# A change to a kernel

A Trainium2 kernel in Tile. Each change is traced through the code before it is run; then its result is given, and at the end why.

## The inputs

From the reference program:

~~~python
D_MODEL = 1024
BATCH = 1
SEQ = 256
DEPTH = 2
MLA_HEADS = 8
MLA_NOPE = 64
MLA_ROPE = 32
MLA_V = 64
MLA_Q_RANK = 256
MLA_KV_RANK = 128
Q_BLOCK = 128
CONV_CH = 512
CONV_WIDTH = 31
RET_HEADS = 4
RET_DK = 128
RET_DV = 256
RET_CHUNK = 128
FFN_HIDDEN = -(-8 * D_MODEL // (3 * 256)) * 256
N_BRANCH = 3
ROPE_BASE = 10000.0
EPS = 1e-6
IN_SPLITS = (MLA_Q_RANK, MLA_KV_RANK, MLA_ROPE, 2 * CONV_CH,
             RET_HEADS * RET_DK, RET_HEADS * RET_DK, RET_HEADS * RET_DV, RET_HEADS * RET_DV,
             N_BRANCH * D_MODEL)
IN_COLS = (MLA_Q_RANK + MLA_KV_RANK + MLA_ROPE + 2 * CONV_CH + 2 * RET_HEADS * RET_DK
           + 2 * RET_HEADS * RET_DV + N_BRANCH * D_MODEL)
kernel_name = "hybrid_mla_conformer_retention_encoder"
~~~

The reference program's inputs, by name, type and shape:

~~~text
x: float32 [1, 256, 1024]
positions: int32 [1, 256]
ln_mix_pre: float32 [2, 1024]
ln_mix_post: float32 [2, 1024]
ln_ffn_pre: float32 [2, 1024]
ln_ffn_post: float32 [2, 1024]
w_in: float32 [2, 1024, 7584]
mla_q_norm: float32 [2, 256]
mla_w_uq: float32 [2, 256, 768]
mla_kv_norm: float32 [2, 128]
mla_w_ukv: float32 [2, 128, 1024]
mla_w_o: float32 [2, 512, 1024]
conv_w_dw: float32 [2, 31, 512]
conv_b_dw: float32 [2, 512]
conv_ln_g: float32 [2, 512]
conv_ln_b: float32 [2, 512]
conv_w_pw: float32 [2, 512, 1024]
ret_decay_logits: float32 [2, 2, 4]
ret_gn_g: float32 [2, 1024]
ret_w_o: float32 [2, 1024, 1024]
w_out: float32 [2, 1024, 1024]
ffn_w_gate: float32 [2, 1024, 2816]
ffn_w_up: float32 [2, 1024, 2816]
ffn_w_down: float32 [2, 2816, 1024]
~~~

## The kernel

This version passes the check below.

~~~python
from contextlib import ExitStack
import concourse.bass as bass
import concourse.tile as tile
from concourse import mybir
from concourse.masks import make_identity
from concourse._compat import with_exitstack
F32 = mybir.dt.float32
F32R = mybir.dt.float32r
BF16 = mybir.dt.bfloat16
I32 = mybir.dt.int32
AF = mybir.ActivationFunctionType
ALU = mybir.AluOpType
AX = mybir.AxisListType
P = 128
D = 1024
SEQ = 256
NB = SEQ // P
DEPTH = 2
KT = D // P
LAG = 5
N_BRANCH = 3
VD = 7
NOPS = 0
TAPS = 1
NHI = 8
NLO = 8
NRAW = 4
WARM = 10
FFN = 2816
FT = FFN // P
EPS = 1e-6
MH, NOPE, ROPE, MV = 8, 64, 32, 64
QK = NOPE + ROPE
QR, KVR = 256, 128
RH, DK, DV = 4, 128, 256
CH, CW = 512, 31
PADW = SEQ + CW - 1
C_A = 0
C_CONV = QR + KVR + ROPE
C_RQ = C_CONV + 2 * CH
C_RK = C_RQ + RH * DK
C_RV = C_RK + RH * DK
C_RG = C_RV + RH * DV
C_GATE = C_RG + RH * DV
INV2PI = 0.15915494309189535
MAGIC = 12582912.0
PI = 3.1415925
TWO_PI_1 = 6.28125
TWO_PI_2 = 0.00193500518798828125
TWO_PI_3 = 3.0199159819567e-07
@with_exitstack
def tile_hybrid_encoder(
    ctx: ExitStack,
    tc: tile.TileContext,
    x: bass.AP,
    positions: bass.AP,
    ln_mix_pre: bass.AP,
    ln_mix_post: bass.AP,
    ln_ffn_pre: bass.AP,
    ln_ffn_post: bass.AP,
    w_in: bass.AP,
    mla_q_norm: bass.AP,
    mla_w_uq: bass.AP,
    mla_kv_norm: bass.AP,
    mla_w_ukv: bass.AP,
    mla_w_o: bass.AP,
    conv_w_dw: bass.AP,
    conv_b_dw: bass.AP,
    conv_ln_g: bass.AP,
    conv_ln_b: bass.AP,
    conv_w_pw: bass.AP,
    ret_decay_logits: bass.AP,
    ret_gn_g: bass.AP,
    ret_w_o: bass.AP,
    w_out: bass.AP,
    ffn_w_gate: bass.AP,
    ffn_w_up: bass.AP,
    ffn_w_down: bass.AP,
    inv_col: bass.AP,
    inv_row: bass.AP,
    rel: bass.AP,
    out: bass.AP,
):
    nc = tc.nc
    V, S, G, T = nc.vector, nc.scalar, nc.gpsimd, nc.tensor
    cst = ctx.enter_context(tc.tile_pool(name="cst", bufs=1))
    wp = ctx.enter_context(tc.tile_pool(name="wp", bufs=8))
    act = ctx.enter_context(tc.tile_pool(name="act", bufs=1))
    sm = ctx.enter_context(tc.tile_pool(name="sm", bufs=5))
    pacc = ctx.enter_context(tc.tile_pool(name="pacc", bufs=4, space=bass.MemoryType.PSUM))
    ptp = ctx.enter_context(tc.tile_pool(name="ptp", bufs=4, space=bass.MemoryType.PSUM))
    def big(name, dt=F32):
        return act.tile([P, 2048], dt, tag="big", name=name, bufs=8)
    def mid(name):
        return act.tile([P, 1024], F32, tag="mid", name=name, bufs=7)
    def half(name):
        return act.tile([P, 512], F32, tag="half", name=name, bufs=7)
    def acc():
        return pacc.tile([P, 512], F32, tag="acc", name="acc")
    def tp():
        return ptp.tile([P, 512], F32, tag="tp", name="tp")
    xs = cst.tile([P, NB, D], F32, tag="xs", name="xs")
    grow1 = mid("grow1")
    nc.sync.dma_start(grow1[0:1, :], ln_mix_pre[0:1, :])
    nc.sync.dma_start(xs[:, 0, :], x[0, 0:P, :])
    ones = cst.tile([1, P], F32, tag="ones", name="ones")
    V.memset(ones, 1.0)
    warm = act.tile([P, 512], BF16, tag="half", name="warm", bufs=7)
    G.memset(warm, 0.0)
    pw = tp()
    gfirst = [acc() for _ in range(2)]
    for i in range(WARM):
        T.matmul(pw, warm[:, :P], warm, start=True, stop=True)
        if i == 3:
            for c in range(2):
                T.matmul(gfirst[c], ones, grow1[0:1, c * 512:(c + 1) * 512], start=True, stop=True)
    ident = cst.tile([P, P], F32, tag="ident", name="ident")
    make_identity(nc, ident)
    nhalf = cst.tile([P, 8], F32, tag="nhalf", name="nhalf")
    G.memset(nhalf, -0.5)
    def rsqrt_eps(out_ap, var_ap):
        G.tensor_scalar(out_ap, var_ap, EPS, None, op0=ALU.add)
        G.tensor_tensor(out_ap, out_ap, nhalf[:, 0:out_ap.shape[-1]], op=ALU.pow)
    def rsqrt_sum(rs, ss):
        G.tensor_scalar(rs, ss[:, 1:2], ss[:, 0:1], EPS, op0=ALU.add, op1=ALU.add)
        G.tensor_tensor(rs, rs, nhalf[:, 0:1], op=ALU.pow)
    vec_steps = []
    pe_steps = []
    def nop():
        pass
    def drain(q, n=None):
        n = len(q) if n is None else min(n, len(q))
        for _ in range(n):
            q.pop(0)()
    def hi_tile():
        return wp.tile([P, 1024], F32R, tag="whi", name="whi", bufs=NHI)
    def lo_tile():
        return wp.tile([P, 1024], F32R, tag="wlo", name="wlo", bufs=NLO)
    def wraw(src, k, c):
        raw = wp.tile([P, 1024], F32, tag="raw", name="raw", bufs=NRAW)
        nc.sync.dma_start(raw[:, :k * c].rearrange("p (k c) -> p k c", k=k),
                          src.rearrange("(k p) c -> p k c", p=P))
        return raw
    def wunit(src, k, c):
        n = k * c
        raw = wraw(src, k, c)[:, :n]
        hi = hi_tile()[:, :n]
        S.copy(hi, raw)
        lo = lo_tile()[:, :n]
        V.tensor_sub(lo, raw, hi.bitcast(F32))
        drain(vec_steps, TAPS)
        return tuple(t.rearrange("p (k c) -> p k c", k=k) for t in (hi, lo))
    def split(hi, lo, src):
        S.copy(hi, src)
        V.tensor_sub(lo, src, hi.bitcast(F32))
    def mm3(o, lh, ll, rh, rl, start, stop):
        T.matmul(o, lh, rh, start=start, stop=False)
        T.matmul(o, lh, rl, start=False, stop=False)
        T.matmul(o, ll, rh, start=False, stop=stop)
    def tok_mm(o, a, b, k0, unit, k, first, last):
        ah, al = a
        wh, wl = unit
        for i in range(k):
            sl = slice(b * P, (b + 1) * P)
            mm3(o, ah[:, k0 + i, sl], al[:, k0 + i, sl], wh[:, i, :], wl[:, i, :],
                first and i == 0, last and i == k - 1)
    def tok_group(w, col, c, a, evac):
        units = [wunit(w[2 * i * P:(2 * i + 2) * P, col:col + c], 2, c) for i in range(4)]
        banks = [acc() for _ in range(NB)]
        for i in range(4):
            for b in range(NB):
                tok_mm(banks[b][:, :c], a, b, 2 * i, units[i], 2, i == 0, i == 3)
            if i == 3:
                for b in range(NB):
                    evac(b, banks[b])
            drain(pe_steps, 1)
    def feat_group(w, col, a, nk, evac):
        ah, al = a
        units = [wunit(w[k0 * P:(k0 + 4) * P, col:col + 256], 4, 256) for k0 in range(0, nk, 4)]
        ps = acc()
        pv = ps.rearrange("p (j n) -> p j n", j=2)
        for j in range(2):
            for k in range(nk):
                wh, wl = units[k // 4]
                js = slice(j * P, (j + 1) * P)
                mm3(pv[:, j, :], wh[:, k % 4, js], wl[:, k % 4, js], ah[:, k, :], al[:, k, :],
                    k == 0, k == nk - 1)
            if j == 1:
                evac(ps)
            if j == 1 or nk == KT:
                drain(pe_steps, 1)
    def gain_tile(src):
        t = mid("gain")
        nc.sync.dma_start(t, src.partition_broadcast(P))
        return t
    def halves():
        return [slice(c * 512, (c + 1) * 512) for c in range(2)]
    def new_hT():
        return tuple(big(n, F32R).rearrange("p (k n) -> p k n", k=KT) for n in ("hTh", "hTl"))
    def pre_norm(b, hn, ss, gain, hT):
        rs = sm.tile([P, 1], F32, tag="rs", name="rs")
        rsqrt_sum(rs, ss)
        for c, cs in enumerate(halves()):
            V.scalar_tensor_tensor(hn[:, cs], xs[:, b, cs], rs, gain[c], op0=ALU.mult, op1=ALU.mult)
        def transposes():
            for c in range(2):
                ps = tp()
                for j in range(4):
                    T.transpose(ps[:, j * P:(j + 1) * P], hn[:, (4 * c + j) * P:(4 * c + j + 1) * P], ident)
                pv = ps.rearrange("p (j n) -> p j n", j=4)
                split(hT[0][:, 4 * c:4 * c + 4, b * P:(b + 1) * P],
                      hT[1][:, 4 * c:4 * c + 4, b * P:(b + 1) * P], pv)
        return transposes
    def first_norm(b, gain, hT):
        hn = mid("hn")
        ss = sm.tile([P, 2], F32, tag="ss2", name="ss2")
        S.activation(hn[:, :512], xs[:, b, :512], AF.Square, scale=1.0 / 32.0, accum_out=ss[:, 0:1])
        V.scalar_tensor_tensor(hn[:, 512:], xs[:, b, 512:], 1.0 / D, xs[:, b, 512:],
                               op0=ALU.mult, op1=ALU.mult, accum_out=ss[:, 1:2])
        pre_norm(b, hn, ss, gain, hT)()
    def boundary(b, banks, gpost, gpre, hT):
        fg = mid("fg")
        ss = sm.tile([P, 2], F32, tag="ss2", name="ss2")
        rs = sm.tile([P, 1], F32, tag="rs", name="rs")
        for c, cs in enumerate(halves()):
            jk = half("junk")
            S.activation(jk, banks[c], AF.Square, scale=1.0 / 32.0, accum_out=ss[:, c:c + 1])
            V.tensor_tensor(fg[:, cs], banks[c], gpost[:, cs], op=ALU.mult)
        rsqrt_sum(rs, ss)
        if hT is not None:
            hn = mid("hn")
            s2 = sm.tile([P, 2], F32, tag="ss2", name="ss2")
        for c, cs in enumerate(halves()):
            V.scalar_tensor_tensor(xs[:, b, cs], fg[:, cs], rs, xs[:, b, cs], op0=ALU.mult, op1=ALU.add)
            if hT is not None:
                S.activation(hn[:, cs], xs[:, b, cs], AF.Square, scale=1.0 / 32.0, accum_out=s2[:, c:c + 1])
            else:
                nc.sync.dma_start(out[0, b * P:(b + 1) * P, cs], xs[:, b, cs])
        return None if hT is None else pre_norm(b, hn, s2, [gpre[:, cs] for cs in halves()], hT)
    HR = ROPE // 2
    NA = SEQ + NB * HR
    cosT = cst.tile([P, NA], F32, tag="cosT", name="cosT")
    sinT = cst.tile([P, NA], F32, tag="sinT", name="sinT")
    cosr = cosT[:, SEQ:].rearrange("p (b n) -> p b n", b=NB)
    sinr = sinT[:, SEQ:].rearrange("p (b n) -> p b n", b=NB)
    cosq = cst.tile([P, NB, HR], F32, tag="cosq", name="cosq")
    sinq = cst.tile([P, NB, HR], F32, tag="sinq", name="sinq")
    lg = cst.tile([P, DEPTH * 2 * RH], F32, tag="lg", name="lg")
    relt = cst.tile([P, 512], F32, tag="relt", name="relt")
    kpad = cst.tile([P, NB, QK], F32, tag="kpad", name="kpad")
    G.memset(kpad, 0.0)
    def setup_tables():
        pos_i = cst.tile([P, NB], I32, tag="posi", name="pos_i")
        nc.sync.dma_start(pos_i, positions.rearrange("o (b p) -> p (o b)", p=P),
                          allow_slow_non_contiguous=True)
        pos_r = act.tile([P, 512], I32, tag="half", name="pos_r", bufs=7)[:, :SEQ]
        nc.sync.dma_start(pos_r, positions[0].partition_broadcast(P))
        inv = half("inv")[:, :HR + 1]
        nc.sync.dma_start(inv[:, :1], inv_col)
        nc.sync.dma_start(inv[:, 1:], inv_row.partition_broadcast(P))
        lgt = half("lgt")
        n = DEPTH * 2 * RH
        xl = lgt[:, 0:n]
        nc.sync.dma_start(xl, ret_decay_logits.rearrange("l t h -> (l t h)").partition_broadcast(P))
        nc.sync.dma_start(relt, rel)
        pos = sm.tile([P, NB], F32, tag="pos", name="pos", bufs=1)
        V.tensor_copy(pos, pos_i)
        av = half("ang")[:, :NA]
        tv = half("tmp")[:, :NA]
        V.tensor_copy(av[:, :SEQ], pos_r)
        V.tensor_scalar(av[:, :SEQ], av[:, :SEQ], inv[:, 0:1], None, op0=ALU.mult)
        for b in range(NB):
            V.tensor_scalar(av[:, SEQ + b * HR:SEQ + (b + 1) * HR], inv[:, 1:], pos[:, b:b + 1], None, op0=ALU.mult)
        for dst, shift, off in ((sinT, 0.0, 0.0), (cosT, 0.25, 1.5707963267948966)):
            V.tensor_scalar(tv, av, INV2PI, shift, op0=ALU.mult, op1=ALU.add)
            V.tensor_scalar(tv, tv, MAGIC, None, op0=ALU.add)
            V.tensor_scalar(tv, tv, MAGIC, None, op0=ALU.subtract)
            V.scalar_tensor_tensor(dst, tv, -TWO_PI_1, av, op0=ALU.mult, op1=ALU.add)
            V.scalar_tensor_tensor(dst, tv, -TWO_PI_2, dst, op0=ALU.mult, op1=ALU.add)
            V.scalar_tensor_tensor(dst, tv, -TWO_PI_3, dst, op0=ALU.mult, op1=ALU.add)
            if off:
                V.tensor_scalar(dst, dst, off, None, op0=ALU.add)
            V.tensor_scalar(dst, dst, PI, -PI, op0=ALU.min, op1=ALU.max)
            S.activation(dst, dst, AF.Sin)
        sc = float(QK) ** -0.5
        V.tensor_scalar(cosq, cosr, sc, None, op0=ALU.mult)
        V.tensor_scalar(sinq, sinr, sc, None, op0=ALU.mult)
        u = lgt[:, 16:32]
        s = lgt[:, 32:48]
        s2 = lgt[:, 48:64]
        q = lgt[:, 64:80]
        V.tensor_scalar(u, xl, -1.0, None, op0=ALU.mult)
        V.tensor_tensor(u, u, xl, op=ALU.min)
        S.activation(u, u, AF.Exp)
        V.tensor_scalar(s, u, 2.0, None, op0=ALU.add)
        V.reciprocal(s, s)
        V.tensor_tensor(s, s, u, op=ALU.mult)
        V.tensor_tensor(s2, s, s, op=ALU.mult)
        V.tensor_scalar(q, s2, 1.0 / 17.0, 1.0 / 15.0, op0=ALU.mult, op1=ALU.add)
        for d in (13.0, 11.0, 9.0, 7.0, 5.0, 3.0, 1.0):
            V.tensor_tensor(q, q, s2, op=ALU.mult)
            V.tensor_scalar(q, q, 1.0 / d, None, op0=ALU.add)
        V.tensor_tensor(q, q, s, op=ALU.mult)
        V.tensor_scalar(xl, xl, 0.0, None, op0=ALU.min)
        V.scalar_tensor_tensor(lg, q, -2.0, xl, op0=ALU.mult, op1=ALU.add)
    def rope(dst, src, c, s, tmp):
        h, n = src.shape[1], src.shape[3]
        V.tensor_tensor(dst, src, c.unsqueeze(1).unsqueeze(1).broadcast_to([P, h, 2, n]), op=ALU.mult)
        sb = s.unsqueeze(1).broadcast_to([P, h, n])
        V.tensor_tensor(tmp[:, :, 0, :], src[:, :, 1, :], sb, op=ALU.mult)
        V.tensor_tensor(tmp[:, :, 1, :], src[:, :, 0, :], sb, op=ALU.mult)
        V.tensor_tensor(dst[:, :, 0, :], dst[:, :, 0, :], tmp[:, :, 0, :], op=ALU.subtract)
        V.tensor_tensor(dst[:, :, 1, :], dst[:, :, 1, :], tmp[:, :, 1, :], op=ALU.add)
    hT = new_hT()
    late = None
    def a_unit(win, i):
        return wunit(win[2 * i * P:(2 * i + 2) * P, C_A:C_CONV], 2, C_CONV)
    first_norm(0, gfirst, hT)
    ua = [a_unit(w_in[0], i) for i in range(2)]
    nc.sync.dma_start(xs[:, 1, :], x[0, P:2 * P, :])
    first_norm(1, gfirst, hT)
    for l in range(DEPTH):
        win = w_in[l]
        if l == 0:
            ua += [a_unit(win, i) for i in range(2, 4)]
        else:
            ua = [a_unit(win, i) for i in range(4)]
        uv = [wunit(win[2 * i * P:(2 * i + 2) * P, C_RV:C_RV + 512], 2, 512) for i in range(4)]
        gqkv = half("gqkv")[:, :QR + KVR]
        nc.sync.dma_start(gqkv[:, :QR], mla_q_norm[l].partition_broadcast(P))
        nc.sync.dma_start(gqkv[:, QR:], mla_kv_norm[l].partition_broadcast(P))
        prow = half("prow")
        nc.sync.dma_start(prow[0:CW, :], conv_w_dw[l])
        nc.sync.dma_start(prow[CW:CW + 1, :], conv_b_dw[l:l + 1, :])
        nc.sync.dma_start(prow[CW + 1:CW + 2, :], conv_ln_g[l:l + 1, :])
        nc.sync.dma_start(prow[CW + 2:CW + 3, :], conv_ln_b[l:l + 1, :])
        grow = act.tile([KT, P], F32, tag="grow", name="grow")
        nc.sync.dma_start(grow, ret_gn_g[l].rearrange("(k p) -> k p", p=P))
        cT = big("cT", F32R)
        cTh, cTl = (cT[:, i * 768:(i + 1) * 768].rearrange("p (k n) -> p k n", k=3) for i in range(2))
        kT = big("kT").rearrange("p (h n) -> p h n", h=MH)
        vrh, vrl = (big(n, F32R).rearrange("p (b n) -> p b n", b=NB) for n in ("vrh", "vrl"))
        rqT = mid("rqT").rearrange("p (h n) -> p h n", h=RH)
        rkT = mid("rkT").rearrange("p (h n) -> p h n", h=RH)
        V4 = "p (h j n) -> p h j n"
        def ret_rope(dstT, g):
            def f(ps):
                pv = ps.rearrange("p (j n) -> p j n", j=2)
                t = half("rt").rearrange("p (j n) -> p j n", j=2)
                d = dstT[:, 2 * g:2 * g + 2, :]
                R = DK // 2
                V.tensor_tensor(d, pv, cosT[:, :SEQ].unsqueeze(1).broadcast_to([P, 2, SEQ]), op=ALU.mult)
                sb = sinT[:, :SEQ].unsqueeze(1).broadcast_to([P, 2, SEQ])
                V.tensor_tensor(t[:R], pv[R:], sb[R:], op=ALU.mult)
                V.tensor_tensor(t[R:], pv[:R], sb[:R], op=ALU.mult)
                V.tensor_tensor(d, d, t, op=ALU.add)
            return f
        def latent(pa, b):
            cn = half("cn")
            ss = sm.tile([P, 2], F32, tag="ss2", name="ss2")
            S.activation(cn[:, :QR], pa[:, :QR], AF.Square, scale=1.0 / 16.0, accum_out=ss[:, 0:1])
            S.activation(cn[:, QR:QR + KVR], pa[:, QR:QR + KVR], AF.Square,
                         scale=float(KVR) ** -0.5, accum_out=ss[:, 1:2])
            rs = sm.tile([P, 2], F32, tag="rs2", name="rs2")
            rsqrt_eps(rs, ss)
            V.scalar_tensor_tensor(cn[:, :QR], pa[:, :QR], rs[:, 0:1], gqkv[:, :QR],
                                   op0=ALU.mult, op1=ALU.mult)
            V.scalar_tensor_tensor(cn[:, QR:QR + KVR], pa[:, QR:QR + KVR], rs[:, 1:2], gqkv[:, QR:],
                                   op0=ALU.mult, op1=ALU.mult)
            tk = sm.tile([P, ROPE], F32, tag="tk", name="tk", bufs=2)
            rope(kpad[:, b, NOPE:].rearrange(V4, h=1, j=2),
                 pa[:, QR + KVR:C_CONV].rearrange(V4, h=1, j=2),
                 cosr[:, b, :], sinr[:, b, :], tk.rearrange(V4, h=1, j=2))
            def f():
                pc = tp()
                for j in range(3):
                    T.transpose(pc[:, j * P:(j + 1) * P], cn[:, j * P:(j + 1) * P], ident)
                T.transpose(pc[:QK, 3 * P:4 * P], kpad[:, b, :], ident)
                S.copy(kT[NOPE:QK, :, b * P:(b + 1) * P],
                       pc[NOPE:QK, 3 * P:4 * P].unsqueeze(1).broadcast_to([ROPE, MH, P]))
                split(cTh[:, :, b * P:(b + 1) * P], cTl[:, :, b * P:(b + 1) * P],
                      pc[:, :3 * P].rearrange("p (j n) -> p j n", j=3))
            return f
        pas = [acc() for _ in range(NB)]
        pvs = [acc() for _ in range(NB)]
        for c, b in ((0, 0), (0, 1), (1, 0), (1, 1)) if l == 0 else ((0, 0), (1, 0), (0, 1), (1, 1)):
            for i in range(4):
                if c == 0:
                    tok_mm(pas[b][:, :C_CONV], hT, b, 2 * i, ua[i], 2, i == 0, i == 3)
                else:
                    tok_mm(pvs[b], hT, b, 2 * i, uv[i], 2, i == 0, i == 3)
                if c == 1 and b == 0 and late is not None and 4 + i == LAG:
                    late()
            if c == 1:
                split(vrh[:, b, :512], vrl[:, b, :512], pvs[b])
        if l == 0:
            setup_tables()
        ccol = act.tile([P, 4, 34], F32, tag="ccol", name="ccol")
        gcol = act.tile([P, KT], F32, tag="gcol", name="gcol")
        def columns():
            pcol = tp()
            for j in range(4):
                T.transpose(pcol[:, j * 34:(j + 1) * 34], prow[0:34, j * P:(j + 1) * P], ident[:34, :34])
            T.transpose(pcol[:, 136:136 + KT], grow, ident[:KT, :KT])
            pcv = pcol[:, :4 * 34].rearrange("p (j n) -> p j n", j=4)
            V.tensor_copy(ccol[:, :, CW:], pcv[:, :, CW:])
            V.tensor_scalar(ccol[:, :, :CW], pcv[:, :, :CW], 0.5, None, op0=ALU.mult)
            V.tensor_copy(gcol, pcol[:, 136:136 + KT])
        pe_steps.append(columns)
        for b in range(NB):
            pe_steps.append(latent(pas[b], b))
        apad = act.tile([P, 4, PADW], F32, tag="apad", name="apad")
        H = CW // 2
        G.memset(apad[:, :, 0:H], 0.0)
        G.memset(apad[:, :, H + SEQ:], 0.0)
        for g in range(2):
            th = half("th")
            feat_group(win, C_CONV + CH + 256 * g, hT, KT,
                       lambda ps: S.activation(th, ps, AF.Tanh, scale=0.5))
            feat_group(win, C_CONV + 256 * g, hT, KT, lambda ps: V.scalar_tensor_tensor(
                apad[:, 2 * g:2 * g + 2, H:H + SEQ], th.rearrange("p (j n) -> p j n", j=2), 1.0,
                ps.rearrange("p (j n) -> p j n", j=2), op0=ALU.add, op1=ALU.mult))
        cacc = mid("cacc").rearrange("p (j n) -> p j n", j=4)
        def tap(j, w):
            def f():
                src = apad[:, j, w:w + SEQ]
                if w == 0:
                    V.tensor_scalar(cacc[:, j, :], src, ccol[:, j, 0:1], ccol[:, j, CW:CW + 1],
                                    op0=ALU.mult, op1=ALU.add)
                else:
                    V.scalar_tensor_tensor(cacc[:, j, :], src, ccol[:, j, w:w + 1], cacc[:, j, :],
                                           op0=ALU.mult, op1=ALU.add)
            return f
        for j in range(4):
            for w in range(CW):
                vec_steps.append(tap(j, w))
        drain(pe_steps)
        qT = big("qT").rearrange("p (h n) -> p h n", h=MH)
        vtok = mid("vtok").rearrange("p (b h d) -> p b h d", b=NB, h=MH)
        QC = MH * QK // 2
        sc = float(QK) ** -0.5
        upe = hi_tile(), lo_tile()
        upv = [t[:, :512].rearrange("p (k h d) -> p k h d", k=2, h=MH) for t in upe]
        un = []
        for c in range(2):
            rv = wraw(mla_w_uq[l][:, c * QC:(c + 1) * QC], 2, QC)[:, :2 * QC].rearrange("p (k h d) -> p k h d", k=2, h=4)
            u = hi_tile(), lo_tile()
            uv = [t[:, :512].rearrange("p (k h d) -> p k h d", k=2, h=4) for t in u]
            for k in range(2):
                split(uv[0][:, k], uv[1][:, k], rv[:, k, :, :NOPE])
                split(upv[0][:, k, 4 * c:4 * c + 4], upv[1][:, k, 4 * c:4 * c + 4], rv[:, k, :, NOPE:])
            un.append([t[:, :512].rearrange("p (k c) -> p k c", k=2) for t in u])
        upe = [t[:, :512].rearrange("p (k c) -> p k c", k=2) for t in upe]
        rv = wraw(mla_w_ukv[l], 1, 1024).rearrange("p (h t d) -> p t h d", h=MH, t=2)
        u = hi_tile(), lo_tile()
        uv = [t.rearrange("p (t h d) -> p t h d", t=2, h=MH) for t in u]
        for t in range(2):
            split(uv[0][:, t], uv[1][:, t], rv[:, t])
        uk, uw = ([t[:, i * 512:(i + 1) * 512].rearrange("p (k c) -> p k c", k=1) for t in u] for i in range(2))
        def up_T(dst, u, ug, a, k0, nk, scale):
            def f():
                pq = acc()
                for j in range(2):
                    for k in range(nk):
                        js = slice(ug * 256 + j * P, ug * 256 + (j + 1) * P)
                        mm3(pq[:, j * SEQ:(j + 1) * SEQ], u[0][:, k, js], u[1][:, k, js],
                            a[0][:, k0 + k, :], a[1][:, k0 + k, :], k == 0, k == nk - 1)
                pv = pq.rearrange("p (j n) -> p j n", j=2)
                for i in range(2):
                    S.activation(dst[:NOPE, i::2, :], pv[i * NOPE:(i + 1) * NOPE], AF.Copy, scale=scale)
            return f
        qpe = half("qpe").rearrange("p (b c) -> p b c", b=NB)
        pq = acc()
        for b in range(NB):
            tok_mm(pq[:, b * 256:(b + 1) * 256], (cTh, cTl), b, 0, upe, 2, True, True)
        for b in range(NB):
            tq = half("tq")[:, :256]
            V5 = "p (h j n) -> p h j n"
            rope(qpe[:, b].rearrange(V5, h=MH, j=2), pq[:, b * 256:(b + 1) * 256].rearrange(V5, h=MH, j=2),
                 cosq[:, b, :], sinq[:, b, :], tq.rearrange(V5, h=MH, j=2))
        for c in range(2):
            up_T(qT[:, 4 * c:4 * c + 4, :], un[c], 0, (cTh, cTl), 0, 2, sc)()
        for c in range(2):
            up_T(kT[:, 4 * c:4 * c + 4, :], uk, c, (cTh, cTl), 2, 1, 1.0)()
        for b in range(NB):
            pk = acc()
            tok_mm(pk, (cTh, cTl), b, 2, uw, 1, True, True)
            S.copy(vtok[:, b].rearrange("p h d -> p (h d)"), pk)
        def qpe_T():
            pt = tp()
            for g in range(2):
                for b in range(NB):
                    T.transpose(pt[:, g * SEQ + b * P:g * SEQ + (b + 1) * P], qpe[:, b, g * P:(g + 1) * P], ident)
            pv = pt.rearrange("p (g n) -> p g n", g=2)
            for i in range(4):
                S.copy(qT[NOPE:QK, i::4, :], pv[i * ROPE:(i + 1) * ROPE])
        pe_steps.append(qpe_T)
        for g in range(2):
            feat_group(win, C_RQ + g * 256, hT, KT, ret_rope(rqT, g))
        for g in range(2):
            feat_group(win, C_RK + g * 256, hT, KT, ret_rope(rkT, g))
        oTr = big("oTr", F32R)
        oTh = oTr[:, :1024].rearrange("p (k n) -> p k n", k=4)
        oTl = oTr[:, 1024:].rearrange("p (k n) -> p k n", k=4)
        NPR = MH // 2
        pTs, pes = {}, {}
        def mla_b(pr):
            def f():
                for b in range(NB):
                    ps = tp()
                    for j in range(2):
                        T.matmul(ps[:, j * SEQ:(j + 1) * SEQ], qT[:QK, 2 * pr + j, b * P:(b + 1) * P],
                                 kT[:QK, 2 * pr + j, :], start=True, stop=True)
                    nm = sm.tile([P, 2], F32, tag="nm", name="nm")
                    V.reduce_max(nm, ps.rearrange("p (j n) -> p j n", j=2), axis=AX.X, negate=True)
                    pe = half("pe")
                    sme = sm.tile([P, 2], F32, tag="sme", name="sme")
                    for j in range(2):
                        js = slice(j * SEQ, (j + 1) * SEQ)
                        S.activation(pe[:, js], ps[:, js], AF.Exp, bias=nm[:, j:j + 1],
                                     accum_out=sme[:, j:j + 1])
                    V.reciprocal(sme, sme)
                    for j in range(2):
                        js = slice(j * SEQ, (j + 1) * SEQ)
                        S.activation(pe[:, js], pe[:, js], AF.Copy, scale=sme[:, j:j + 1])
                    pes[pr, b] = pe
            return f
        def mla_c(pr):
            def f():
                pT = mid("pT").rearrange("p (h k n) -> p h k n", h=2, k=2)
                pTs[pr] = pT
                for b in range(NB):
                    pe = pes.pop((pr, b))
                    pt = tp()
                    for jk in range(4):
                        T.transpose(pt[:, jk * P:(jk + 1) * P], pe[:, jk * P:(jk + 1) * P], ident)
                    S.copy(pT[:, :, :, b * P:(b + 1) * P],
                           pt.rearrange("p (h k n) -> p h k n", h=2, k=2))
            return f
        def mla_d(pr):
            def f():
                pT = pTs.pop(pr)
                po = tp()
                for k in range(NB):
                    for j in range(2):
                        T.matmul(po[64 * j:64 * j + 64, :SEQ], vtok[:, k, 2 * pr + j, :], pT[:, j, k, :],
                                 start=(k == 0), stop=(k == NB - 1))
                split(oTh[:, pr, :], oTl[:, pr, :], po[:, :SEQ])
            return f
        for t in range(NPR + 2):
            for d, stage in ((0, mla_b), (1, mla_c), (2, mla_d)):
                if 0 <= t - d < NPR:
                    pe_steps.append(stage(t - d))
        gs = big("gs").rearrange("p (b n) -> p b n", b=NB)
        tok_group(win, C_RV + 512, 512, hT, lambda b, ps: split(vrh[:, b, 512:], vrl[:, b, 512:], ps))
        for c, cs in enumerate(halves()):
            tok_group(win, C_RG + c * 512, 512, hT, lambda b, ps: S.activation(gs[:, b, cs], ps, AF.Silu))
        drain(pe_steps)
        onT = []
        sTs, ons = {}, {}
        def ret_a(h):
            def f():
                dec = half("dec")
                hf, hb = l * 2 * RH + h, (l * 2 + 1) * RH + h
                S.activation(dec[:, 0:256], relt[:, 0:256], AF.Exp, scale=lg[:, hb:hb + 1])
                S.activation(dec[:, 256:512], relt[:, 256:512], AF.Exp, scale=lg[:, hf:hf + 1])
                V.tensor_tensor(dec[:, P:2 * P], dec[:, P:2 * P], dec[:, 2 * P:3 * P], op=ALU.mult)
                ps = tp()
                for k in range(NB):
                    T.matmul(ps[:, k * SEQ:(k + 1) * SEQ], rkT[:, h, k * P:(k + 1) * P], rqT[:, h, :],
                             start=True, stop=True)
                sT = half("sT")
                dv = dec.rearrange("p (i n) -> p i n", i=4)
                for k in range(NB):
                    ks = slice(k * SEQ, (k + 1) * SEQ)
                    V.scalar_tensor_tensor(sT[:, ks].rearrange("p (i n) -> p i n", i=2),
                                           ps[:, ks].rearrange("p (i n) -> p i n", i=2),
                                           float(DK) ** -0.5, dv[:, 1::2, :] if k == 0 else dv[:, 0:2, :],
                                           op0=ALU.mult, op1=ALU.mult)
                sh = act.tile([P, 512], F32R, tag="half", name="sTh", bufs=7)
                sl = act.tile([P, 512], F32R, tag="half", name="sTl", bufs=7)
                split(sh, sl, sT)
                sTs[h] = sh, sl
            return f
        def ret_b(h):
            def f():
                sh, sl = sTs.pop(h)
                po = tp()
                for b in range(NB):
                    for k in range(NB):
                        ks = slice(k * SEQ + b * P, k * SEQ + (b + 1) * P)
                        hs = slice(h * DV, (h + 1) * DV)
                        mm3(po[:, b * DV:(b + 1) * DV], sh[:, ks], sl[:, ks], vrh[:, k, hs], vrl[:, k, hs],
                            k == 0, k == NB - 1)
                st = sm.tile([P, NB, 6], F32, tag="st", name="st")
                mv = sm.tile([P, NB, 2], F32, tag="mv", name="mv")
                for b in range(NB):
                    V.bn_stats(st[:, b, :], po[:, b * DV:(b + 1) * DV])
                    V.bn_aggr(mv[:, b, :], st[:, b, :])
                rs = sm.tile([P, 2], F32, tag="rs2", name="rs2")
                rsqrt_eps(rs, mv[:, :, 1])
                on = half("on")
                for b in range(NB):
                    bs = slice(b * DV, (b + 1) * DV)
                    V.scalar_tensor_tensor(on[:, bs], po[:, bs], mv[:, b, 0:1], gs[:, b, h * DV:(h + 1) * DV],
                                           op0=ALU.subtract, op1=ALU.mult)
                    S.activation(on[:, bs], on[:, bs], AF.Copy, scale=rs[:, b:b + 1])
                ons[h] = on
            return f
        def ret_c(h):
            def f():
                if not onT:
                    onT.extend(big(n, F32R).rearrange("p (k n) -> p k n", k=KT) for n in ("onTh", "onTl"))
                on = ons.pop(h)
                pt = tp()
                for j in range(2):
                    for b in range(NB):
                        T.transpose(pt[:, j * SEQ + b * P:j * SEQ + (b + 1) * P],
                                    on[:, b * DV + j * P:b * DV + (j + 1) * P], ident)
                for j in range(2):
                    k = 2 * h + j
                    js = slice(j * SEQ, (j + 1) * SEQ)
                    S.activation(onT[0][:, k, :], pt[:, js], AF.Copy, scale=gcol[:, k:k + 1])
                    V.scalar_tensor_tensor(onT[1][:, k, :], pt[:, js], gcol[:, k:k + 1],
                                           onT[0][:, k, :].bitcast(F32), op0=ALU.mult, op1=ALU.subtract)
            return f
        for t in range(RH + 3):
            for d, stage in ((0, ret_a), (1, ret_b), (3, ret_c)):
                if 0 <= t - d < RH:
                    if d == 3 and t - d == RH - 1:
                        pe_steps.extend([nop] * NOPS)
                    pe_steps.append(stage(t - d))
        sT2 = []
        zb = []
        def conv_a(b):
            def f():
                pt = tp()
                for j in range(4):
                    T.transpose(pt[:, j * P:(j + 1) * P], cacc[:, j, b * P:(b + 1) * P], ident)
                st = sm.tile([P, 6], F32, tag="st1", name="st1")
                mv = sm.tile([P, 2], F32, tag="mv1", name="mv1")
                V.bn_stats(st, pt)
                V.bn_aggr(mv, st)
                rs = sm.tile([P, 1], F32, tag="rs", name="rs")
                rsqrt_eps(rs, mv[:, 1:2])
                z = half("z")
                V.tensor_scalar(z, pt, mv[:, 0:1], rs, op0=ALU.subtract, op1=ALU.mult)
                zb.append(z)
            return f
        def conv_b(g):
            def f():
                if not sT2:
                    sr = big("sr", F32R)
                    sT2.extend(sr[:, i * 1024:(i + 1) * 1024].rearrange("p (k n) -> p k n", k=4) for i in range(2))
                pt = tp()
                for j in range(2):
                    for b in range(NB):
                        T.transpose(pt[:, j * SEQ + b * P:j * SEQ + (b + 1) * P],
                                    zb[b][:, (2 * g + j) * P:(2 * g + j + 1) * P], ident)
                sf = half("sf")
                for j in range(2):
                    js = slice(j * SEQ, (j + 1) * SEQ)
                    S.activation(sf[:, js], pt[:, js], AF.Silu, scale=ccol[:, 2 * g + j, CW + 1:CW + 2],
                                 bias=ccol[:, 2 * g + j, CW + 2:CW + 3])
                split(sT2[0][:, 2 * g:2 * g + 2, :], sT2[1][:, 2 * g:2 * g + 2, :],
                      sf.rearrange("p (j n) -> p j n", j=2))
            return f
        m = big("m")
        mT = []
        branches = ((0, mla_w_o[l], (oTh, oTl), 4), (2, ret_w_o[l], onT, 8), (1, conv_w_pw[l], sT2, 4))
        items = [(n, g) for n in range(N_BRANCH) for g in range(4)]
        ths = {}
        def gate(n, g):
            ths[n, g] = half("th")
            feat_group(win, C_GATE + branches[n][0] * D + g * 256, hT, KT,
                       lambda ps: S.activation(ths[n, g], ps, AF.Tanh, scale=0.5))
        def merge(n, g):
            def f(ps):
                th = ths.pop((n, g))
                mg = m[:, g * 512:(g + 1) * 512]
                if n == 0:
                    V.scalar_tensor_tensor(mg, th, 1.0, ps, op0=ALU.add, op1=ALU.mult)
                    return
                V.scalar_tensor_tensor(th, th, 1.0, ps, op0=ALU.add, op1=ALU.mult)
                V.tensor_add(mg, mg, th)
                if n == 2:
                    if not mT:
                        mT.extend(big(nm, F32R).rearrange("p (k n) -> p k n", k=KT) for nm in ("mTh", "mTl"))
                    hi, lo = (t[:, 2 * g:2 * g + 2, :].rearrange("p k n -> p (k n)") for t in mT)
                    S.activation(hi, mg, AF.Copy, scale=0.5)
                    V.scalar_tensor_tensor(lo, mg, 0.5, hi.bitcast(F32), op0=ALU.mult, op1=ALU.subtract)
            return f
        for i in range(len(items) + 1):
            if i == VD:
                drain(vec_steps)
                pe_steps.extend([conv_a(0), conv_a(1), nop, nop, conv_b(0), conv_b(1)])
            if i < len(items):
                gate(*items[i])
            if i > 0:
                n, g = items[i - 1]
                if n and g == 0:
                    drain(pe_steps)
                br, w, a, nk = branches[n]
                feat_group(w, g * 256, a, nk, merge(n, g))
        gpost, gpre = gain_tile(ln_mix_post[l]), gain_tile(ln_ffn_pre[l])
        uo = [[wunit(w_out[l][2 * i * P:(2 * i + 2) * P, cs], 2, 512) for i in range(4)] for cs in halves()]
        hT = new_hT()
        late = None
        for b in range(NB):
            banks = []
            for c in range(2):
                pw = acc()
                for i in range(4):
                    tok_mm(pw, mT, b, 2 * i, uo[c][i], 2, i == 0, i == 3)
                    if late is not None and 4 * c + i == LAG:
                        late()
                banks.append(pw)
            late = boundary(b, banks, gpost, gpre, hT)
        hid = [(big(f"hidh{i}", F32R).rearrange("p (k n) -> p k n", k=8),
                big(f"hidl{i}", F32R).rearrange("p (k n) -> p k n", k=8)) for i in range(3)]
        ug, uu = [[wunit(w[l][2 * i * P:(2 * i + 2) * P, 0:512], 2, 512) for i in range(4)]
                  for w in (ffn_w_gate, ffn_w_up)]
        def hid_t(sg, b):
            def f():
                pt = tp()
                for j in range(4):
                    T.transpose(pt[:, j * P:(j + 1) * P], sg[:, j * P:(j + 1) * P], ident)
                split(hid[0][0][:, 0:4, b * P:(b + 1) * P], hid[0][1][:, 0:4, b * P:(b + 1) * P],
                      pt.rearrange("p (j n) -> p j n", j=4))
            return f
        for b in range(NB):
            pg = acc()
            for i in range(4):
                tok_mm(pg, hT, b, 2 * i, ug[i], 2, i == 0, i == 3)
            sg = half("sg")
            S.activation(sg, pg, AF.Silu)
            pu = acc()
            for i in range(4):
                tok_mm(pu, hT, b, 2 * i, uu[i], 2, i == 0, i == 3)
                if b == 0 and 4 + i == LAG:
                    late()
            V.tensor_tensor(sg, sg, pu, op=ALU.mult)
            pe_steps.append(hid_t(sg, b))
        for g in range(2, FT // 2):
            sg = half("sg")
            feat_group(ffn_w_gate[l], g * 256, hT, KT, lambda ps: S.activation(sg, ps, AF.Silu))
            def up(ps):
                V.tensor_tensor(sg, sg, ps, op=ALU.mult)
                hh, hl = hid[g // 4]
                k0 = (2 * g) % 8
                split(hh[:, k0:k0 + 2, :], hl[:, k0:k0 + 2, :], sg.rearrange("p (j n) -> p j n", j=2))
            feat_group(ffn_w_up[l], g * 256, hT, KT, up)
        drain(pe_steps)
        LAST = 4
        NP = FT // 2
        banks = [[acc() for _ in range(2)] for _ in range(NB)]
        def down_unit(i, cs):
            return wunit(ffn_w_down[l][2 * i * P:(2 * i + 2) * P, cs], 2, 512)
        for i in range(NP - LAST):
            for c, cs in enumerate(halves()):
                u = down_unit(i, cs)
                for b in range(NB):
                    tok_mm(banks[b][c], hid[i // 4], b, (2 * i) % 8, u, 2, i == 0, False)
        gpost = gain_tile(ln_ffn_post[l])
        ud = [[down_unit(i, cs) for i in range(NP - LAST, NP)] for cs in halves()]
        hT = None
        if l < DEPTH - 1:
            hT = new_hT()
            gpre = gain_tile(ln_mix_pre[l + 1])
        for b in range(NB):
            for c in range(2):
                for i in range(NP - LAST, NP):
                    tok_mm(banks[b][c], hid[i // 4], b, (2 * i) % 8, ud[c][i - NP + LAST], 2, False, i == NP - 1)
                    if b == 1 and hT is not None and LAST * c + i - NP + LAST == LAG:
                        late()
            late = boundary(b, banks[b], gpost, gpre, hT)
_INS = ["x", "positions", "ln_mix_pre", "ln_mix_post", "ln_ffn_pre", "ln_ffn_post", "w_in",
        "mla_q_norm", "mla_w_uq", "mla_kv_norm", "mla_w_ukv", "mla_w_o",
        "conv_w_dw", "conv_b_dw", "conv_ln_g", "conv_ln_b", "conv_w_pw",
        "ret_decay_logits", "ret_gn_g", "ret_w_o", "w_out",
        "ffn_w_gate", "ffn_w_up", "ffn_w_down"]
_OUTS = [((1, SEQ, D), "float32")]
def _constants():
    import numpy as np
    f = np.float32
    def inv(dim):
        return np.power(f(10000.0), -(np.arange(0, dim, 2, dtype=f) / f(dim)), dtype=f)
    r = np.arange(P, dtype=f)[None, :] - np.arange(P, dtype=f)[:, None]
    dist = np.concatenate([P - r, np.maximum(-r, 0), np.maximum(r, 0), P + r], axis=1)
    i = inv(DK)
    return {"inv_col": np.concatenate([i, -i])[:, None], "inv_row": inv(ROPE), "rel": dist.astype(f)}
def kernel(**inputs):
    import numpy as _np
    import concourse.bacc as _bacc
    import concourse.tile as _tile
    from concourse import mybir as _mybir
    from concourse.bass_utils import run_bass_kernel_spmd as _run
    nc = _bacc.Bacc("TRN2", target_bir_lowering=False, num_devices=1)
    arrays, args = {}, []
    named = [(name, inputs[name]) for name in _INS] + list(_constants().items())
    for name, a in named:
        a = _np.ascontiguousarray(a)
        arrays[f"in_{name}_dram"] = a
        args.append(nc.dram_tensor(f"in_{name}_dram", a.shape, _mybir.dt.from_np(a.dtype), kind="ExternalInput").ap())
    for i, (shape, dtype) in enumerate(_OUTS):
        dt = _mybir.dt.from_np(_np.dtype(dtype))
        args.append(nc.dram_tensor(f"out_{i}_dram", shape, dt, kind="ExternalOutput").ap())
    with _tile.TileContext(nc) as tc:
        tile_hybrid_encoder(tc, *args)
    r = _run(nc, [arrays], core_ids=[0])
    got = tuple(r.results[0][f"out_{i}_dram"] for i in range(len(_OUTS)))
    return got[0]
~~~

## The check

Each version is built for the chip and then run in the instruction-level simulator with its race detector on. The run must end, and the outputs must be finite and agree with the reference within bounds. A version can fail by a data race, a semaphore race, a deadlock, NaN or inf, wrong values, a read of memory that it has not written, or a refusal by the build. The simulator fills memory that was never written with NaN and refuses most reads of bytes that still belong to an earlier tile. Tile gives a tile its slot at its first write; tiles of one tag take their slots in the order in which the code first writes them, while other ready work may be reordered; a deadlock over slots is found when the kernel is built.

## Change 1, to the kernel above

~~~diff
--- before.py
+++ after.py
@@ -21,10 +21,10 @@
 N_BRANCH = 3
 VD = 7
 NOPS = 0
-TAPS = 1
-NHI = 8
+TAPS = 2
+NHI = 9
 NLO = 8
-NRAW = 4
+NRAW = 5
 WARM = 10
 FFN = 2816
 FT = FFN // P
@@ -92,7 +92,7 @@
     def big(name, dt=F32):
         return act.tile([P, 2048], dt, tag="big", name=name, bufs=8)
     def mid(name):
-        return act.tile([P, 1024], F32, tag="mid", name=name, bufs=7)
+        return act.tile([P, 1024], F32, tag="mid", name=name, bufs=5)
     def half(name):
         return act.tile([P, 512], F32, tag="half", name=name, bufs=7)
     def acc():
~~~

### Trace

1. The diff, in order.
 - `TAPS` 1→2: each `wunit` pops two convolution taps from `vec_steps`; touches `cacc`, `apad`, `ccol`.
 - `NHI` 8→9: tag `whi`, one more slot of 4 KiB per partition.
 - `NRAW` 4→5: tag `raw`, one more slot of 4 KiB.
 - `mid` bufs 7→5: two fewer slots of 4 KiB. Users: `grow1`, `hn`, `rqT`, `rkT`, `cacc`, `vtok`, `pT`, `gain`, `fg`.

2. Space. +4096 +4096 −8192 = 0 bytes per partition. No growth, so no refusal for space.

3. `TAPS`: can a tap run before its data? Taps are appended after both conv `feat_group` passes have filled `apad`. `drain(pe_steps)` follows and runs `columns`, which writes `ccol`. The up-projections use `wraw`, which pops nothing, so the first pop is in the first `wunit` of `feat_group(win, C_RQ...)`. Popping is FIFO: w=0 initializes each `cacc[:, j, :]` before it is accumulated.

 Before `i == VD`: 8 units for RQ/RK, 12 for the `tok_group` calls, 14 for gates 0..6, 4+4 for merges 0..5, hence 42 units and 84 taps. The other 40 of 124 run in `drain(vec_steps)`, ahead of `conv_a`. No tap is lost or crosses into the next layer.

4. `NHI` against `NLO`. Unequal counts only loosen `whi`. The largest blocks (`ua`+`uv`, `uo`, `ug`+`uu`, `ud`) hold eight units, and `NLO` is still 8. `raw` is freed after its copy and subtract. Nothing tightens.

5. `mid` at the start: `grow1`, `hn`, `hn` are three tiles. In a layer the first writes run `vtok` (copy from `pk`), `cacc` (first tap), `rqT`, `rkT`, then `pT(0..3)`. `vtok` lives to `mla_d(3)`, `rqT`/`rkT` to `ret_a(3)`, `cacc` to `conv_a`. Four are held, leaving one slot for all `pT` tiles.

6. Does `pT` need two? The steps are b0, b1, c0, b2, c1, d0, b3, c2, d1, c3, d2, d3. `mla_c(1)` writes `pT(1)` before `mla_d(0)` reads `pT(0)`. So the `S.copy` into `pT(1)` must wait for matmuls later in the code. Is there a cycle?
 `mla_d(0)` needs `pT(0)`, `vtok` and a `tp` slot. c1 holds two of the four `tp` slots with its blocked transposes; b2's two `ps` tiles free after max and exp, independent of `pT(1)`. So `po` gets a slot, d0 completes, and `pT(0)` is released.

7. The middle trip is harder. Each `tok_group` drains four steps, so c2 ends the second group and d1 comes after the third group's four `wunit` calls and its i=0 matmuls. The copy into `pT(2)` waits for d1. If ScalarE and PE were bound to code order, the `S.copy(hi, raw)` of the third group would sit behind it, while the PE matmuls before d1 wait for that `hi`: a cycle.
 That code order is not fixed, however. The `hi` copy belongs to tag `whi`, is ready once its DMA lands, and can be scheduled ahead of a copy without a slot. d1 itself depends only on `pT(1)`, `vtok` and a `tp` tile, not on those matmuls. For `tp`: c2 holds two, b3's `ps` tiles free by themselves, `po` of d1 fits. No tile of `mid` stands between `pT(2)` and d1.

8. Last trip: c3 waits for d2, whose `po` follows c3's two tiles. c2's pair is gone by then, since `pT(2)` was filled; `po` of d1 goes after its split. It closes. `pT(3)` is read by d3 with nothing further queued on it.

9. A comparable forward wait at `ret_a(3)`: `half` holds `on0`, `on1`, `sTh2`, `sTl2`, a gate `th`, `sT`, `sTh3`, and `sTl3` is an eighth against seven; it waits for the later `ret_b(2)`. The printed check passes with that pattern, which shows that such a forward wait can resolve.

10. Later `mid` use: `gpost`, `gpre`, `fg0`, `hn0`, `fg1` make five; `hn1` takes the slot of `fg0`, freed by the `xs` update of boundary 0. `hn0` goes after `late()` inside the b=1 matmuls. The down projection repeats this; its `hn1` is read by `late()` in layer 1 before `vtok`. Values depend on none of these counts, and slot reuse is ordered by Tile's releases.

11. Weighing. The only possible fault is a deadlock over `mid` around `pT(2)`. The riskiest new access, the copy into `pT` in `mla_c`, is closed by `T.matmul(po[...], vtok[...], pT[...])` in `mla_d`, which needs nothing from the blocked copy. The forecast is that the version builds and passes, with some doubt left on the scheduler.

Verdict before the run: it passes the check (chance of passing: 79 in 100).

### Result

The version passed the check.

## Why change 1 passed

A near version deadlocked:

~~~text
DeadlockException: Deadlock detected!
Tile pT_1218 (needed by I-1224, InstTensorCopy from kernel.py::537) is waiting for a slot of tag 'mid' of pool 'act' (bufs=4); all of that tag's slots are held by cacc_700, rkT_223, rqT_222, vtok_702.
Tile acc_1538 (needed by I-1539, InstMatmult from kernel.py::157) is waiting for a slot of tag 'acc' (without tag= or offset=, a tile's tag is its name) of pool 'pacc' (bufs=4); all of that tag's slots are held by acc_1299, acc_1300, acc_1436, acc_1437.
[cut]
~~~

From that version to this one:

~~~diff
--- before.py
+++ after.py
@@ -22,8 +22,8 @@
 VD = 7
 NOPS = 0
-TAPS = 1
-NHI = 8
+TAPS = 2
+NHI = 9
 NLO = 8
-NRAW = 4
+NRAW = 5
 WARM = 10
 FFN = 2816
@@ -93,5 +93,5 @@
         return act.tile([P, 2048], dt, tag="big", name=name, bufs=8)
     def mid(name):
-        return act.tile([P, 1024], F32, tag="mid", name=name, bufs=4)
+        return act.tile([P, 1024], F32, tag="mid", name=name, bufs=5)
     def half(name):
         return act.tile([P, 512], F32, tag="half", name=name, bufs=7)
~~~

The tight place is tag `mid`, now `bufs=5`. By the time the attention steps run, four tiles have been written and are still needed: `vtok` (until `mla_d(3)`), `cacc` (until `conv_a`), `rqT` and `rkT` (until `ret_a(3)`). One slot is left for every `pT`.

That slot recycles. The next `pT` copy comes before the previous `mla_d` in code order, but the matmul reading `vtok[:, k, 2 * pr + j, :], pT[:, j, k, :]` needs only the older `pT`, `vtok` and a `tp` slot. It can complete while the copy waits, and releases the slot.

The near version has `bufs=4`. Its message says `pT_1218` waits and that `cacc_700, rkT_223, rqT_222, vtok_702` hold all the slots: likely the first `pT`, with none left. `vtok` cannot be released before `mla_d`, which reads `pT`; the other holders are last read in later steps, by instructions that write `tp` tiles, and these take their slots after `po` of `mla_d`. The `acc_1538` wait is likely a consequence, since the message does not link the two.

The deciding rule comes from the message and the stated slot rule: a tile needs a free slot at its first write, and tiles of a tag take slots in code order. `TAPS`, `NHI` and `NRAW` also differ, but the printed part of the message names neither `whi` nor `raw`, and `TAPS` moves neither the first write of `cacc` nor its last read; `bufs=5` with the old counts was not run. The pass settles nothing about a chip.

The trace in hindsight. Step 5 decided it: "Four are held, leaving one slot for all `pT` tiles"; the near version's message names exactly those four. Steps 6 to 8 then showed that the one slot recycles.

Recounted: 42 units give 84 taps with 40 of 124 left; the space change is 0 bytes; at `ret_a(3)` the eighth `half` tile is `sTl3`. One detail of step 3 is false: `columns` stands first in `pe_steps` when the conv passes begin, so the first conv `feat_group` runs it in its `drain(pe_steps, 1)` at `j == 0`, and the later `drain(pe_steps)` finds the queue empty. Its conclusion holds, since `ccol` is still written before the first tap.

Step 7 rested on the scheduler moving the ready `hi` copy ahead of the blocked `pT` copy, and step 9 on the earlier passing run for its own wait. The result settles the doubt in step 11: the build found no deadlock around `pT(2)`. The trace named no second fault.

To carry over. When `bufs` of a shared tag is cut, list the tiles still needed when the next tile of that tag is first written. Check that at least one slot remains, or that the reader freeing one needs nothing from the waiting write.
